# A change to a kernel

A Trainium2 kernel in Tile. Each change is traced through the code before it is run; then its result is given, and at the end why.

## The inputs

From the reference program:

~~~python
D_MODEL = 1024
BATCH = 1
SEQ = 256
DEPTH = 1
GRID_W = 64
CTX_LEN = 256
N_MIXERS = 2
MIXER_DELTA = 0
MIXER_HYENA = 1
N_DELTA_LAYERS = (DEPTH - MIXER_DELTA + N_MIXERS - 1) // N_MIXERS
N_HYENA_LAYERS = (DEPTH - MIXER_HYENA + N_MIXERS - 1) // N_MIXERS
EPS = 1e-6
DN_HEAD_DIM = 128
DN_HEADS = D_MODEL // DN_HEAD_DIM
DN_INNER = DN_HEADS * DN_HEAD_DIM
DN_CONV = 5
DN_CHUNK = 64
DN_CHUNK_LOG2 = 6
DN_PROJ = 4 * DN_INNER + 4 * DN_HEADS
HY_WIDTH = D_MODEL
HY_SHORT = 3
HY_BANDS = 16
HY_EMB = 1 + 2 * HY_BANDS
HY_FF = 64
HY_FAST = 0.3
HY_SLOW = 1.5
HY_TARGET = 1e-2
PEER_HEADS = 8
PEER_NKEYS = 128
PEER_EXPERTS = PEER_NKEYS * PEER_NKEYS
PEER_DK = 256
PEER_TOPK = 16
PEER_BLOCK = 128
DEPTH_2 = 2
D_MIX = D_MODEL
SSD_WIDTH = D_MIX // 2
SSD_HEAD_DIM = 64
SSD_HEADS = SSD_WIDTH // SSD_HEAD_DIM
SSD_GROUPS = 2
SSD_STATE = 64
SSD_CONV = 4
SSD_CONV_DIM = SSD_WIDTH + 2 * SSD_GROUPS * SSD_STATE
SSD_CHUNK = 128
DT_MIN = 0.001
DT_MAX = 0.1
HGRN_WIDTH = D_MIX // 4
def setup_inputs(seed=0):
    out = dict(first_inputs(seed))
    for name, value in second_inputs(seed + 1).items():
        if name != "x":
            out[name + "_2"] = value
    return out
def setup_inputs(seed=0):
    import zlib
    import numpy as np
    out = dict(_drawn_inputs(seed))
    spreads = {}
    factors = {'norm_g': 3.61,
     'dn_norm_g': 5.266,
     'norm_mix_g_2': 3.36,
     'norm_ffn_g_2': 3.298,
     'final_norm_g_2': 2.896,
     'conv_b_2': 6.155,
     'ssd_d_2': 2.807,
     'ssd_norm_g_2': 5.566,
     'hgrn_lower_bounds_2': 6.656,
     'hgrn_norm_g_2': 8.0,
     'b_grp_2': 6.705,
     'b_exp_2': 5.292}
    for name, (base, spread) in spreads.items():
        noise = np.random.default_rng([zlib.crc32(name.encode()), seed]).standard_normal(out[name].shape)
        drawn = base * np.exp(spread * noise) if base else spread * noise
        out[name] = jnp.asarray(drawn.astype(out[name].dtype))
    for name, factor in factors.items():
        out[name] = (out[name] * factor).astype(out[name].dtype)
    return out
~~~

## The kernel

This version passes the check below. Parts that the changes do not touch are left out, as marked.

~~~python
from contextlib import ExitStack
import numpy as np
import concourse.bass as bass
import concourse.tile as tile
from concourse import mybir
F32 = mybir.dt.float32
F32R = mybir.dt.float32r
BF16 = mybir.dt.bfloat16
U32 = mybir.dt.uint32
AF = mybir.ActivationFunctionType
ALU = mybir.AluOpType
PSUM = bass.MemoryType.PSUM
EPS = 1e-6
D = 1024
KC = 8
NH = 8
# ... lines 17 to 21 left out
class Ker:
    def __init__(self, tc, a, out):
        self.tc, self.nc, self.a, self.out = tc, tc.nc, a, out
    def split_w(self, raw, pool, bufs, tag, eng="gpsimd"):
        nc = self.nc
        hi = pool.tile(list(raw.shape), F32R, name=tag + "h", bufs=bufs)
        lo = pool.tile(list(raw.shape), F32R, name=tag + "l", bufs=bufs)
        nc.scalar.activation(hi[:], raw, AF.Copy)
        e = nc.gpsimd if eng == "gpsimd" else nc.vector
        e.tensor_tensor(lo[:], raw, hi[:].bitcast(F32), ALU.subtract)
        return hi, lo
    def mm3(self, out, L, R, first, last):
        mm = self.nc.tensor.matmul
        mm(out, L[0], R[0], start=first, stop=False)
        mm(out, L[0], R[1], start=False, stop=False)
        mm(out, L[1], R[0], start=False, stop=last)
    def consts(self, st):
# ... lines 39 to 60 left out
        self.dram = st.enter_context(tc.tile_pool(name="scr", bufs=1, space=bass.MemoryType.DRAM))
        self.x = cp.tile([128, 2, D], F32, name="x")
    def sm(self, name):
        o, n = self.so[name]
        return self.small[:, o:o + n]
# ... lines 66 to 68 left out
        ps = pp.tile([128, 512], F32, name="adaps")
# ... lines 70 to 96 left out
    def gate_bcast(self, key, chunk, dst):
        t, g = divmod(2 * chunk, 4)
        d = self.ada_rows[key, t][:]
        self.nc.sync.dma_start(dst, bass.AP(tensor=d.tensor, offset=d.offset + g * 512, ap=[[0, 128], [1, 1024]]))
# ... lines 101 to 106 left out
    def norm_T(self, xt, ntile, st_pool, pt, g_cols, sh_cols, dst):
        nc = self.nc
        ss = st_pool.tile([128, ntile], F32, name="nss")
# ... lines 110 to 112 left out
        rs = self.rstd(st_pool, ss[:], ntile, 1.0 / D, EPS, "nrs")
# ... lines 114 to 121 left out
    def delta(self):
        tc, nc, a = self.tc, self.nc, self.a
        st = ExitStack()
        sp = st.enter_context(tc.tile_pool(name="d_s", bufs=1))
# ... lines 126 to 129 left out
        s1 = ExitStack()
        with s1:
            cx = s1.enter_context(tc.tile_pool(name="d_cx", bufs=1))
            pa = s1.enter_context(tc.tile_pool(name="d0_pa", bufs=1, space=PSUM))
            pp = s1.enter_context(tc.tile_pool(name="d0_pp", bufs=2, space=PSUM))
            pt = s1.enter_context(tc.tile_pool(name="d0_pt", bufs=2, space=PSUM))
            self.delta_in(cx, sp, ap_, pa, pp, pt)
        wp = st.enter_context(tc.tile_pool(name="d_w", bufs=2))
        wk = st.enter_context(tc.tile_pool(name="d_k", bufs=1))
        bp = st.enter_context(tc.tile_pool(name="d_b", bufs=1))
        pa = st.enter_context(tc.tile_pool(name="d_pa", bufs=1, space=PSUM))
        pt = st.enter_context(tc.tile_pool(name="d_pt", bufs=2, space=PSUM))
        pd = st.enter_context(tc.tile_pool(name="d_pd", bufs=5, space=PSUM))
        self.wp, self.wk, self.bp, self.pt, self.pd = wp, wk, bp, pt, pd
# ... lines 144 to 175 left out
    def delta_in(self, cx, sp, ap_, pa, pp, pt):
# ... lines 177 to 183 left out
        for s, src in ((0, xt), (1, ct)):
            gc = cx.tile([128, KC], F32, name=f"gcol{s}")
            nc.vector.scalar_tensor_tensor(gc[:], self.col("a", s, 1), 1.0, self.sm("norm_g0"), ALU.add, ALU.mult)
            def dst(k, ps, g, sh, s=s):
                sl = slice(s * 256, s * 256 + 256)
# ... lines 189 to 192 left out
        self.H = (self.hhi, self.hlo)
# ... lines 194 to 196 left out
        ps = pp.tile([128, 512], F32, name="pp")
# ... lines 198 to 230 left out
    def proj(self, ci, ntok):
        nc = self.nc
        raw = self.wp.tile([128, KC, 128], F32, name="dw")
        nc.sync.dma_start(raw[:], self.a["dn_w"][ci])
        W = self.split_w(raw[:], self.wp, 2, "dws")
        ps = self.pd.tile([128, 512], F32, name="pd")
# ... lines 237 to 239 left out
    def conv_silu2(self, ps, ci, ntok):
        nc, wk = self.nc, self.wk
# ... lines 242 to 250 left out
        acc = wk.tile([128, 528], F32, name="cacc", bufs=2)
# ... lines 252 to 268 left out
    def l2(self, tp, nb, extra, dst):
        nc, wk = self.nc, self.wk
        ss = wk.tile([128, 4], F32, name="l2ss", bufs=2)
        junk = wk.tile([128, 128], F32, name="junk")
        for b in range(nb):
            nc.scalar.activation(junk[:], tp[:, b, :], AF.Square, accum_out=ss[:, b:b + 1])
        rs = self.rstd(wk, ss[:, 0:nb], nb, extra, 4 * EPS * extra, "l2rs")
# ... lines 276 to 282 left out
    def gmul(self, out, in0, in1):
        self.nc.gpsimd.tensor_tensor(out, in0, in1, ALU.mult)
    def head_k(self, h, A, a0):
        nc, wk, bp, pd = self.nc, self.wk, self.bp, self.pd
# ... lines 287 to 323 left out
    def head_vq(self, h):
        nc, wk, bp, pd = self.nc, self.wk, self.bp, self.pd
# ... lines 326 to 333 left out
        qT = wk.tile([128, 2, 128], F32, name="qT")
# ... lines 335 to 346 left out
        nc, wk, pd = self.nc, self.wk, self.pd
# ... lines 348 to 391 left out
    def delta_out(self):
        nc, a, wk, wp, bp, pd, pt = self.nc, self.a, self.wk, self.wp, self.bp, self.pd, self.pt
        gs = bp.tile([128, 3, D], F32, name="gs", tag="A")
        for j in range(8):
            raw = wp.tile([128, KC, 128], F32, name="dw")
            nc.sync.dma_start(raw[:], a["dn_w"][24 + j])
            W = self.split_w(raw[:], wp, 2, "dws")
# ... lines 399 to 401 left out
            gT = wk.tile([128, 256], F32, name="gT", tag="w512", bufs=6)
# ... lines 403 to 408 left out
            self.gmul(gj, gj, self.sm("dn_norm_g").unsqueeze(1).to_broadcast([128, 2, 128]))
        yy = bp.tile([128, 2, KC, 256], F32R, name="yy", tag="Y")
        yh, yl = yy[:, 0], yy[:, 1]
        ss = wk.tile([128, 16], F32, name="oss")
        junk = wk.tile([128, 128], F32, name="junk")
        for h in range(NH):
            for b in range(2):
                nc.scalar.activation(junk[:], self.o[:, h, b, :], AF.Square, accum_out=ss[:, h * 2 + b:h * 2 + b + 1])
            rs = self.rstd(wk, ss[:, h * 2:h * 2 + 2], 2, 4.0 / 128, 4 * EPS, "ors")
            y = wk.tile([128, 2, 128], F32, name="yg", tag="w512", bufs=6)
            for b in range(2):
                nc.vector.scalar_tensor_tensor(y[:, b, :], self.o[:, h, b, :], rs[:, b:b + 1],
# ... lines 421 to 425 left out
            nc.scalar.activation(yh[:, h, :], f, AF.Copy)
            nc.vector.tensor_tensor(yl[:, h, :], f, yh[:, h, :].bitcast(F32), ALU.subtract)
        gt = gs[:, 2, :]
        self.gate_bcast("a", 2, gt)
        nc.sync.dma_start(self.x[:], a["x"].rearrange("b (i p) d -> p (b i) d", p=128))
        acc = [pd.tile([128, 512], F32, name="pd") for _ in range(4)]
        for k in range(KC):
            raw = wp.tile([128, D], F32, name="dw")
            nc.sync.dma_start(raw[:], a["dn_w_out"][0, k * 128:(k + 1) * 128, :])
            raw = raw[:].rearrange("p (k c) -> p k c", k=KC)
            W = [w[:].rearrange("p k c -> p (k c)") for w in self.split_w(raw, wp, 2, "dws")]
            for i in range(2):
                for j in range(2):
                    self.mm3(acc[i * 2 + j][:], [y[:, k, i * 128:(i + 1) * 128] for y in (yh, yl)],
                             [w[:, j * 512:(j + 1) * 512] for w in W], k == 0, k == KC - 1)
        self.nw = 6
        self.residual(acc, gt, wk)
        tap(nc, "h1", self.x[:])
    def residual(self, acc, gt, wk):
        nc = self.nc
        for i in range(2):
            for j in range(2):
                sl = slice(j * 512, (j + 1) * 512)
                t = wk.tile([128, 512], F32, name="rest", tag="w512", bufs=self.nw)
                nc.vector.tensor_mul(t[:], acc[i * 2 + j][:], gt[:, sl])
                nc.vector.tensor_add(self.x[:, i, sl], self.x[:, i, sl], t[:])
    def softplus(self, pool, out, x, shape):
        nc = self.nc
        e = pool.tile(shape, F32, name="sp_e")
        s = pool.tile(shape, F32, name="sp_s")
        p = pool.tile(shape, F32, name="sp_p")
# ... lines 457 to 469 left out
    def blk_inverse(self, A, Y):
        nc, bp, wk, pd, pt = self.nc, self.bp, self.wk, self.pd, self.pt
        L = bp.tile([128, 32, 32], F32, name="Lt")
# ... lines 473 to 481 left out
        for j in range(31):
# ... lines 483 to 486 left out
            nc.vector.tensor_tensor(po, L[:, j, j + 1:32].unsqueeze(2).to_broadcast([128, n, m]),
                                    T[:, j, 0:m].unsqueeze(1).to_broadcast([128, n, m]), ALU.mult)
# ... lines 489 to 493 left out
        for q in range(8):
# ... lines 495 to 497 left out
            for v in range(2):
# ... lines 499 to 501 left out
                nc.scalar.activation(P5[lo], ps[lo, :, 0:32], AF.Copy)
            for v in range(2):
# ... lines 504 to 506 left out
                nc.scalar.activation(Y[lo, P0:P0 + 4, hi], ps[lo, :, 32:64], AF.Copy, scale=-1.0)
# ... lines 508 to 511 left out
            nc.scalar.activation(X6[:], tp[0:64, :, 0:64], AF.Copy)
# ... lines 513 to 516 left out
            nc.scalar.activation(P6[:], ps[0:64, :, 0:64], AF.Copy)
            for p in range(4):
                mm(ps[0:64, p, 64:128], X6[:, p, :], P6[:, p, :], start=True, stop=True)
            nc.scalar.activation(Y[0:64, P0:P0 + 4, 64:128], ps[0:64, :, 64:128], AF.Copy, scale=-1.0)
            if q % 2 == 1:
                tp = pt.tile([128, 4, 128], F32, name="tp")
                for p in range(4):
                    nc.tensor.transpose(tp[:, p, :], Y[:, P0 + p, :], self.ident)
                nc.scalar.activation(Y[:, P0:P0 + 4, :], tp[:], AF.Copy)
    def peer(self):
        tc, nc, a = self.tc, self.nc, self.a
        st = ExitStack()
# ... lines 529 to 534 stand in the diff
            gc = wk.tile([128, KC], F32, name="pgc", bufs=1)
            nc.vector.scalar_tensor_tensor(gc[:], self.col("a", 0, 4), 1.0, self.sm("norm_g1"), ALU.add, ALU.mult)
            def dst(k, ps, g, sh):
                t = wk.tile([128, 256], F32, name="pnt", bufs=2)
                nc.vector.tensor_scalar(t[:], ps, g, sh, ALU.mult, ALU.add)
# ... lines 540 to 580 stand in the diff
                fx = wk.tile([128, 2, 16], F32, name="tf")
                for p in range(2):
                    self.top16(sc[:, i, p, :], v[:, p, :], ix[:, p, :], wk, 128)
                nc.gpsimd.tensor_copy(fx[:], ix[:])
                cand = wk.tile([128, 16, 16], F32, name="cand", bufs=1)
                nc.vector.tensor_tensor(cand[:], v[:, 0, :].unsqueeze(2).to_broadcast([128, 16, 16]),
                                        v[:, 1, :].unsqueeze(1).to_broadcast([128, 16, 16]), ALU.add)
                pos = wk.tile([128, 16], U32, name="pos")
                self.top16(cand[:].rearrange("p a b -> p (a b)"), top[:, i, h, :], pos[:], wk, 256)
                ab = wk.tile([128, 2, 16], U32, name="ab")
                abf = wk.tile([128, 2, 16], F32, name="abf")
                nc.vector.tensor_scalar(ab[:, 0, :], pos[:], 4, None, ALU.logical_shift_right)
                nc.vector.tensor_scalar(ab[:, 1, :], pos[:], 15, None, ALU.bitwise_and)
                nc.vector.tensor_copy(abf[:], ab[:])
                for p in range(2):
                    oh = wk.tile([128, 16, 16], F32, name="oh", bufs=1)
                    nc.vector.tensor_tensor(oh[:], iota16.unsqueeze(1).to_broadcast([128, 16, 16]),
# ... lines 598 to 607 stand in the diff
            nc.vector.tensor_reduce(z[:], e[:], mybir.AxisListType.X, ALU.add)
            nc.vector.reciprocal(z[:], z[:])
            nc.vector.tensor_tensor(e[:], e[:], z[:].unsqueeze(2).to_broadcast([128, NH, 16]), ALU.mult)
            tp = pt.tile([128, 4, 128], F32, name="tp")
# ... lines 612 to 630 stand in the diff
        nc.vector.max(v[:, 0:8], src)
        nc.vector.max_index(ix[:, 0:8], v[:, 0:8], src)
# ... lines 633 to 681 stand in the diff
    def rms_rows(self, src, g, wp, wk, dst, tag, bufs):
        nc = self.nc
        ss = wk.tile([128, 2], F32, name="fss")
        junk = wp.tile([128, D], F32, name="fjunk", tag=tag, bufs=bufs)
        for i in range(2):
            nc.scalar.activation(junk[:], src[:, i, :], AF.Square, accum_out=ss[:, i:i + 1])
        rs = self.rstd(wk, ss[:], 2, 1.0 / D, EPS, "frs")
        for i in range(2):
            nc.vector.scalar_tensor_tensor(dst[:, i, :], src[:, i, :], rs[:, i:i + 1], g[:], ALU.mult, ALU.mult)
    def second(self):
        tc, nc, a = self.tc, self.nc, self.a
        st = ExitStack()
        self.cm = st.enter_context(tc.tile_pool(name="l_c", bufs=1))
        self.mw = st.enter_context(tc.tile_pool(name="l_mw", bufs=2))
        c2 = self.cm.tile([128, a["const2"].shape[1]], F32, name="const2")
        nc.sync.dma_start(c2[:], a["const2"])
        self.lmask = [c2[:, i * 128:(i + 1) * 128].bitcast(U32) for i in range(8)]
        self.DM = [c2[:, 1024 + i * 512:1024 + (i + 1) * 512].rearrange("p (h t) -> p h t", h=4) for i in range(2)]
        self.cosT = c2[:, 2048:2112].rearrange("p (i f) -> p i f", i=2)
        self.sinT = c2[:, 2112:2176].rearrange("p (i f) -> p i f", i=2)
        lb = self.sm("hgrn_lb").rearrange("p (l c) -> p l c", l=2)
        t = self.cm.tile([128, 8, 2], F32, name="lbt")
        V = nc.vector
        V.tensor_max(t[:, 0], lb[:, 0], lb[:, 1])
        for l in range(2):
            V.tensor_sub(t[:, 1 + l], lb[:, l], t[:, 0])
        nc.scalar.activation(t[:, 1:3], t[:, 1:3], AF.Exp)
        V.tensor_add(t[:, 3], t[:, 1], t[:, 2])
        V.reciprocal(t[:, 3], t[:, 3])
        for l in range(2):
            V.tensor_mul(t[:, 1 + l], t[:, 1 + l], t[:, 3])
        V.tensor_sub(t[:, 4], t[:, 1], t[:, 1])
        V.tensor_add(t[:, 5], t[:, 1], t[:, 2])
        V.tensor_sub(t[:, 5], t[:, 5], t[:, 1])
        self.fc = self.cm.tile([128, 2, 2, 2], F32, name="fc")
        for l in range(2):
            V.tensor_scalar(self.fc[:, l, 0], t[:, 4 + l], -0.5, 0.5, ALU.mult, ALU.add)
            V.tensor_scalar(self.fc[:, l, 1], t[:, 4 + l], 0.5, 0.5, ALU.mult, ALU.add)
        for l in range(2):
            self.mixer(l)
            self.moe(l)
        with ExitStack() as s1:
            wp = s1.enter_context(tc.tile_pool(name="f_w", bufs=1))
            fg = wp.tile([128, D], F32, name="fg2")
            self.row_bcast(fg[:], a["final_norm_g_2"])
            ot = wp.tile([128, 2, D], F32, name="ot")
            self.rms_rows(self.x, fg, wp, wp, ot, "fj", 1)
            nc.sync.dma_start(self.out.rearrange("b (i p) d -> p (b i) d", p=128), ot[:])
        st.close()
    def mixer(self, l):
        tc, nc, a = self.tc, self.nc, self.a
        st = ExitStack()
        sp = st.enter_context(tc.tile_pool(name="m_s", bufs=1))
        wp = st.enter_context(tc.tile_pool(name="m_w", bufs=2))
        wk = st.enter_context(tc.tile_pool(name="m_k", bufs=2))
        pt = st.enter_context(tc.tile_pool(name="m_pt", bufs=2, space=PSUM))
        pd = st.enter_context(tc.tile_pool(name="m_pd", bufs=6, space=PSUM))
        s2 = sp.tile([128, SM2_W], F32, name="small2")
        nc.sync.dma_start(s2[:], a["small2"][l])
# ... lines 741 to 743 left out
        hh = sp.tile([128, KC, 256], F32R, name="mh")
        hl = sp.tile([128, KC, 256], F32R, name="ml")
        self.mod_norm(key, S2("norm_mix"), 0, hh, hl, wk, pt)
        H = (hh, hl)
        pdt = lambda: pd.tile([128, 512], F32, name="pd")
        def chan(ci):
            raw = wp.tile([128, KC, 128], F32, name="mw")
            nc.sync.dma_start(raw[:], a["w2_c"][l, ci])
            W = self.split_w(raw[:], wp, 2, "mws")
            ps = pdt()
            for k in range(KC):
                self.mm3(ps[:, 0:256], [w[:, k, :] for w in W], [h[:, k, :] for h in H], k == 0, k == KC - 1)
            return ps
        def tokm(gi):
            ps = [pdt() for _ in range(2)]
            for kc in range(4):
                raw = wp.tile([128, 2, 512], F32, name="mw")
                nc.sync.dma_start(raw[:], a["w2_t"][l, gi, kc])
                W = [w[:].rearrange("p k c -> p (k c)").rearrange("p (k c) -> p k c", k=2) for w in
                     self.split_w(raw[:].rearrange("p k c -> p (k c)").rearrange("p (k c) -> p k c", k=KC), wp, 2, "mws")]
                for k in range(2):
                    for i in range(2):
                        self.mm3(ps[i][:], [h[:, kc * 2 + k, i * 128:(i + 1) * 128] for h in H],
                                 [w[:, k, :] for w in W], kc + k == 0, kc * 2 + k == KC - 1)
            return ps
        ymix = sp.tile([128, 2, D], F32, name="ymix")
        with ExitStack() as s3:
            hp = s3.enter_context(tc.tile_pool(name="m_h", bufs=1))
            hg = self.hgrn_scores(l, chan, sp, hp, wk, pd)
        lp = st.enter_context(tc.tile_pool(name="m_l", bufs=1))
        dps = chan(0)
        dtT = wk.tile([8, 256], F32, name="dtT")
        nc.scalar.activation(dtT[:], dps[0:8, 0:256], AF.Copy)
# ... lines 777 to 782 left out
        for i in range(2):
            nc.scalar.activation(vi[:, i, :], g1[i][:, 0:256], AF.Copy)
# ... lines 785 to 790 left out
        for i in range(2):
            nc.scalar.activation(rv[:, i, :], g3[i][:, 0:256], AF.Copy)
# ... lines 793 to 800 left out
        yh, yl = hh, hl
        for k in range(KC):
# ... lines 803 to 806 left out
            nc.scalar.activation(yh[:, k, :], f, AF.Copy)
            nc.vector.tensor_tensor(yl[:, k, :], f, yh[:, k, :].bitcast(F32), ALU.subtract)
        gt = lp.tile([128, D], F32, name="gmix")
        self.gate_bcast(key, 2, gt[:])
        acc = [pdt() for _ in range(4)]
        for k in range(KC):
            raw = wp.tile([128, D], F32, name="mw")
            nc.sync.dma_start(raw[:], a["w_out_2"][l, k * 128:(k + 1) * 128, :])
            W = [w[:].rearrange("p k c -> p (k c)") for w in
                 self.split_w(raw[:].rearrange("p (k c) -> p k c", k=KC), wp, 2, "mws")]
            for i in range(2):
                for j in range(2):
                    self.mm3(acc[i * 2 + j][:], [y[:, k, i * 128:(i + 1) * 128] for y in (yh, yl)],
                             [w[:, j * 512:(j + 1) * 512] for w in W], k == 0, k == KC - 1)
        self.nw = 8
        self.residual(acc, gt, wk)
        tap(nc, f"xm{l}", self.x[:])
        st.close()
    def mod_norm(self, key, gcol, c0, hh, hl, wk, pt):
# ... lines 826 to 828 left out
        def dst(k, ps, g, sh):
            t = wk.tile([128, 256], F32, name="mnt", tag="w256", bufs=4)
            nc.vector.tensor_scalar(t[:], ps, g, sh, ALU.mult, ALU.add)
            nc.scalar.activation(hh[:, k, :], t[:], AF.Copy)
            nc.vector.tensor_sub(hl[:, k, :], t[:], hh[:, k, :].bitcast(F32))
        with ExitStack() as s2:
            n1 = s2.enter_context(self.tc.tile_pool(name="m_n", bufs=1))
            self.norm_T(self.x, 2, n1, pt, gc, self.col(key, 0, c0), dst)
    def silu2(self, dst, src, wk):
        nc = self.nc
        n = src.shape[-1]
        t = wk.tile([128, 512], F32, name="sil", tag="w512", bufs=8)
        nc.scalar.activation(t[:, 0:n], src, AF.Tanh, scale=0.5)
        nc.vector.scalar_tensor_tensor(dst, t[:, 0:n], 1.0, src, ALU.add, ALU.mult)
    def conv4(self, ps, j, sp, wk, S2):
# ... lines 844 to 846 left out
        nc.scalar.activation(z[:, 3:259], ps[:, 0:256], AF.Copy)
        w = S2("conv_w")[:, j * 4:j * 4 + 4]
        acc = wk.tile([128, 256], F32, name="c4a", tag="w256", bufs=4)
        nc.vector.tensor_scalar(acc[:], z[:, 0:256], w[:, 0:1], S2("conv_b")[:, j:j + 1], ALU.mult, ALU.add)
        for t in range(1, 4):
            nc.vector.scalar_tensor_tensor(acc[:], z[:, t:t + 256], w[:, t:t + 1], acc[:], ALU.mult, ALU.add)
        s = sp.tile([128, 256], F32, name=f"xbc{j}")
        self.silu2(s[:], acc[:], wk)
        return s
    def hgrn_scores(self, l, chan, sp, hp, wk, pd):
# ... lines 857 to 878 left out
        acc = sp.tile([128, 2, 2, 2, 128], F32, name="hsc")
# ... lines 880 to 928 left out
    def hgrn_ret_out(self, l, hg, vi, sg, qkT, rv, rg, ymix, sp, wk, pd, S2):
        nc = self.nc
        acc, off = hg
        rs = sp.tile([128, 3, 2, 2, 128], F32, name="rsc")
# ... lines 933 to 941 left out
        for i in range(2):
# ... lines 943 to 953 left out
            ss = wk.tile([128, 8], F32, name="oss")
# ... lines 955 to 963 left out
    def ssd(self, l, dtT, xbc, sz, ymix, sp, wk, pt, pd, S2):
# ... lines 965 to 977 left out
        ps = pd.tile([128, 512], F32, name="pd")
# ... lines 979 to 996 left out
        ps = [pd.tile([128, 3, 128], F32, name="pd") for _ in range(2)]
# ... lines 998 to 1005 left out
        for i in range(2):
# ... lines 1007 to 1032 left out
            ss = wk.tile([128, 2], F32, name="sss")
            junk = wk.tile([128, 256], F32, name="sjunk", tag="w256", bufs=4)
            for g in range(2):
                nc.scalar.activation(junk[:], yf[:, g * 256:g * 256 + 256], AF.Square, accum_out=ss[:, g:g + 1])
            rs = self.rstd(wk, ss[:], 2, 1.0 / 256, 4 * EPS, "srs")
            for g in range(2):
                gs = slice(g * 256, g * 256 + 256)
                nc.vector.scalar_tensor_tensor(ymix[:, i, gs], yf[:, gs], rs[:, g:g + 1], S2("ssd_g")[:, gs],
                                               ALU.mult, ALU.mult)
    def moe(self, l):
        tc, nc, a = self.tc, self.nc, self.a
        st = ExitStack()
        sp = st.enter_context(tc.tile_pool(name="x_s", bufs=1))
        wk = st.enter_context(tc.tile_pool(name="x_k", bufs=2))
# ... lines 1047 to 1050 left out
        gt = sp.tile([128, D], F32, name="gffn")
        self.gate_bcast(key, 5, gt[:])
        wr = sp.tile([128, KC, 36], F32, name="wr")
        nc.sync.dma_start(wr[:], a["w2_r"][l])
        xh = sp.tile([128, 2, D], F32R, name="xh")
        xl = sp.tile([128, 2, D], F32R, name="xl")
# ... lines 1057 to 1060 left out
        W = sp.tile([128, 2, 32], F32, name="Wc")
        R = sp.tile([128, 2, 32], F32, name="Rk")
        cnt = sp.tile([128, 32], F32, name="cnt")
        s1 = ExitStack()
        with s1:
            pt = s1.enter_context(tc.tile_pool(name="x_pt", bufs=2, space=PSUM))
            pr = s1.enter_context(tc.tile_pool(name="x_pr", bufs=2, space=PSUM))
            n1 = s1.enter_context(tc.tile_pool(name="x_n", bufs=1))
            lps = pr.tile([36, 256], F32, name="lps")
            def dst(k, ps, g, s):
# ... lines 1071 to 1073 left out
            xn = self.norm_T(self.x, 2, n1, pt, gc, sh, dst)
            nc.scalar.activation(xh[:], xn[:], AF.Copy)
            nc.vector.tensor_sub(xl[:], xn[:], xh[:].bitcast(F32))
            lt = n1.tile([36, 256], F32, name="lt")
            nc.scalar.activation(lt[:], lps[:], AF.Copy)
# ... lines 1079 to 1082 left out
            nc.vector.tensor_add(lg[:], tp[:, 0:2, 0:36], S2("b_r").unsqueeze(1).to_broadcast([128, 2, 36]))
            tap(nc, f"lg{l}", lg[:])
            for i in range(2):
                self.route(lg[:, i, :], E[:, i, :], W[:, i, :], n1)
# ... lines 1087 to 1096 left out
        tap(nc, f"W{l}", W[:])
# ... lines 1098 to 1104 left out
        self.moe_round(l, xh, xl, R, W, gc, sh, gt, sp, wk)
        if EXTRA_ROUNDS:
            n = nc.values_load(nr[0:1, 0:1], min_val=0, max_val=3)
            with tc.For_i(0, n, 1):
                nc.vector.tensor_scalar(R[:], R[:], -64.0, None, ALU.add)
                self.moe_round(l, xh, xl, R, W, gc, sh, gt, sp, wk)
        tap(nc, f"xo{l}", self.x[:])
        st.close()
    def route(self, lg, E, W, n1):
        nc = self.nc
        V = nc.vector
        t = lambda n, w, dt=F32: n1.tile([128, w], dt, name=n)
        iota = self.sm("iota")
        g8 = t("g8", 8)
        V.memset(g8[:], -3.0e38)
        V.tensor_copy(g8[:, 0:4], lg[:, 0:4])
        m8, i8, gi = t("m8", 8), t("i8", 8, U32), t("gi", 8)
        V.max(m8[:], g8[:])
        V.max_index(i8[:], m8[:], g8[:])
        V.tensor_copy(gi[:], i8[:])
        e4, z = t("e4", 4), t("z4", 2)
        V.tensor_scalar(e4[:], lg[:, 0:4], m8[:, 0:1], None, ALU.subtract)
        nc.scalar.activation(e4[:], e4[:], AF.Exp, accum_out=z[:, 0:1])
        V.reciprocal(z[:, 0:1], z[:, 0:1])
        oh = t("oh4", 4)
        V.tensor_scalar(oh[:], iota[:, 0:4], gi[:, 0:1], None, ALU.is_equal)
        sel = n1.tile([128, 8, 4], F32, name="selg")
        V.tensor_tensor(sel[:], lg[:, 4:36].rearrange("p (g e) -> p e g", g=4), oh[:].unsqueeze(1).to_broadcast([128, 8, 4]),
                        ALU.mult)
        ing = t("ing", 8)
        V.tensor_reduce(ing[:], sel[:], mybir.AxisListType.X, ALU.add)
        V.max(m8[:], ing[:])
        V.max_index(i8[:], m8[:], ing[:])
        ei = t("ei", 8)
        V.tensor_copy(ei[:], i8[:])
        V.scalar_tensor_tensor(ei[:, 0:2], gi[:, 0:1].to_broadcast([128, 2]), 8.0, ei[:, 0:2], ALU.mult, ALU.add)
        w = t("w2", 4)
        V.tensor_scalar(w[:, 0:2], m8[:, 0:2], m8[:, 0:1], None, ALU.subtract)
        nc.scalar.activation(w[:, 0:2], w[:, 0:2], AF.Exp, accum_out=w[:, 2:3])
        V.reciprocal(w[:, 2:3], w[:, 2:3])
        V.tensor_mul(w[:, 2:3], w[:, 2:3], z[:, 0:1])
        V.tensor_scalar(w[:, 0:2], w[:, 0:2], w[:, 2:3], None, ALU.mult)
        a, b = t("ea", 32), t("eb", 32)
        V.tensor_scalar(a[:], iota[:, 0:32], ei[:, 0:1], None, ALU.is_equal)
        V.tensor_scalar(b[:], iota[:, 0:32], ei[:, 1:2], None, ALU.is_equal)
        V.tensor_add(E, a[:], b[:])
        V.tensor_scalar(a[:], a[:], w[:, 0:1], None, ALU.mult)
        V.scalar_tensor_tensor(W, b[:], w[:, 1:2], a[:], ALU.mult, ALU.add)
    def moe_round(self, l, xh, xl, R, W, gc, sh, gt, sp0, wk):
        tc, nc, a = self.tc, self.nc, self.a
        st = ExitStack()
        sp = st.enter_context(tc.tile_pool(name="r_s", bufs=1))
        pw = st.enter_context(tc.tile_pool(name="r_pw", bufs=4, space=PSUM))
        pa = st.enter_context(tc.tile_pool(name="r_pa", bufs=1, space=PSUM))
        acc = [pa.tile([128, 512], F32, name=f"macc{n}") for n in range(4)]
# ... lines 1160 to 1169 stand in the diff
            load(4 * q)
            load(4 * q + 1)
            sel = wk.tile([128, 2, 4, 64], F32R, name="sel")
            sw = wk.tile([128, 2, 4, 64], F32, name="selw")
            for i in range(2):
                nc.vector.tensor_tensor(sel[:, i], iota, R[:, i, 4 * q:4 * q + 4].unsqueeze(2).to_broadcast([128, 4, 64]),
                                        ALU.is_equal)
                self.gmul(sw[:, i], sel[:, i].bitcast(F32),
                          W[:, i, 4 * q:4 * q + 4].unsqueeze(2).to_broadcast([128, 4, 64]))
            xe = wk.tile([128, KC, 256], F32, name="xe")
            for k in range(KC):
                ps = pw.tile([128, 512], F32, name="pw")
                ks = slice(k * 128, (k + 1) * 128)
                for i in range(2):
                    r = sel[:, i].rearrange("p e s -> p (e s)")
# ... lines 1185 to 1187 left out
            for pr in range(2):
# ... lines 1189 to 1210 left out
                nc.scalar.activation(hT[:], tp[:, 0:2, :], AF.Copy)
                ds = wk.tile([128, D], F32, name="ds")
                for n in range(2):
# ... lines 1214 to 1220 left out
                    else:
                        nc.scalar.activation(ds[:, 0:512], ps[:], AF.Copy)
                for i in range(2):
                    for n in range(2):
                        mm(acc[2 * i + n][:], sT[:, i * 128:(i + 1) * 128], ds[:, n * 512:(n + 1) * 512],
                           start=e0 == 0, stop=e0 == 30)
        self.nw = 2
        self.residual(acc, gt, wk)
        st.close()
SMALL = [("norm_g0", 8), ("dn_conv", 120), ("a_log", 16), ("dt_bias", 16), ("dn_norm_g", 128), ("norm_g1", 8), ("iota", 128), ("hgrn_lb", 4)]
# ... lines 1231 to 1240 left out
def layout(inp):
# ... lines 1242 to 1250 left out
    sm = {
# ... lines 1252 to 1254 left out
        "norm_g1": colv(f["norm_g"][0, 1]), "iota": bc(i.astype(np.float32)),
        "hgrn_lb": f["hgrn_lower_bounds_2"].reshape(2, 2, 128).transpose(2, 0, 1).reshape(128, 4),
    }
    o["small"] = c(np.concatenate([sm[n] for n, _ in SMALL], 1))
    for n in ("x", "ctx", "ada_w", "ada_b", "w_ada_2", "b_ada_2", "dn_w_out", "peer_v", "final_g", "w_out_2", "final_norm_g_2"):
        o[n] = f[n]
    o["peer_wq"] = c(f["peer_w_q"][0].reshape(8, 128, 16, 128).transpose(2, 1, 0, 3))
    o["peer_keys"] = c(f["peer_keys"][0].reshape(16, 128, 128).transpose(2, 0, 1))
    o["peer_u"] = c(f["peer_u"][0].reshape(128, 128, 8, 128).transpose(0, 3, 2, 1))
# ... lines 1264 to 1267 left out
    for l in range(2):
# ... lines 1269 to 1275 left out
        s2.append(np.concatenate([d[n] for n, _ in SM2], 1))
# ... lines 1277 to 1291 left out
    st = [1280] + [1544, 1672, 1288, 1416] + [512 + 128 * t for t in range(6)]
# ... lines 1293 to 1296 left out
    gu = np.concatenate([f["w_gate_2"], f["w_up_2"]], -1)
# ... lines 1298 to 1321 left out
~~~

## The check

Each version is built for the chip and then run in the instruction-level simulator with its race detector on. The run must end, and the outputs must be finite and agree with the reference within bounds. A version can fail by a data race, a semaphore race, a deadlock, NaN or inf, wrong values, a read of memory that it has not written, or a refusal by the build. The simulator fills memory that was never written with NaN and refuses most reads of bytes that still belong to an earlier tile. Tile gives a tile its slot at its first write; tiles of one tag take their slots in the order in which the code first writes them, while other ready work may be reordered; a deadlock over slots is found when the kernel is built.

## Change 1, to the kernel above

~~~diff
--- before.py
+++ after.py
@@ -529,6 +529,10 @@
         sp = st.enter_context(tc.tile_pool(name="p_s", bufs=1))
         hh = sp.tile([128, KC, 256], F32R, name="ph")
         hl = sp.tile([128, KC, 256], F32R, name="pl")
+        H = (hh, hl)
+        self.ewp = wp = st.enter_context(tc.tile_pool(name="e_w", bufs=3))
+        self.nraw, self.nspl = 0, 0
+        self.xd = self.dram.tile([128, 2, D], F32, name="xd")
         with ExitStack() as s1:
             wk = s1.enter_context(tc.tile_pool(name="p_n", bufs=1))
             pt = s1.enter_context(tc.tile_pool(name="p_npt", bufs=2, space=PSUM))
@@ -540,41 +544,69 @@
                 nc.scalar.activation(hh[:, k, :], t[:], AF.Copy)
                 nc.vector.tensor_sub(hl[:, k, :], t[:], hh[:, k, :].bitcast(F32))
             self.norm_T(self.x, 2, wk, pt, gc, self.col("a", 0, 3), dst)
+            nc.sync.dma_start(self.xd[:], self.x[:])
         gp = st.enter_context(tc.tile_pool(name="p_G", bufs=1))
         G = gp.tile([128, 128, 256], F32, name="G")
-        with ExitStack() as s1:
-            wk = s1.enter_context(tc.tile_pool(name="p_k", bufs=2))
-            pt = s1.enter_context(tc.tile_pool(name="p_pt", bufs=2, space=PSUM))
-            self.peer_route(s1, wk, pt, (hh, hl), G)
-        with ExitStack() as s1:
-            self.peer_experts(s1, (hh, hl), G)
+        ek = st.enter_context(tc.tile_pool(name="e_k", bufs=1))
+        self.eph = st.enter_context(tc.tile_pool(name="e_ph", bufs=3, space=PSUM))
+        self.eG_, self.eH, self.ek = G, H, ek
+        n = self.peer_route(G)
+        self.peer_experts(st, G, n)
         st.close()
-    def peer_route(self, st, wk, pt, H, G):
+    def rawt(self):
+        n = self.nraw % 3
+        self.nraw += 1
+        if n < 2:
+            return self.x[:, n, :]
+        return self.ewp.tile([128, D], F32, name="raw", bufs=1)[:]
+    def esplit(self, src, eng):
+        raw = self.rawt()
+        self.nc.sync.dma_start(raw if len(src.shape) == 2 else raw.rearrange("p (k c) -> p k c", k=KC), src)
+        return [w[:] for w in self.split_w(raw, self.ewp, 3, "es", eng)]
+    def hidden(self, W):
+        ps = self.eph.tile([128, 256], F32, name="hps")
+        W = [w.rearrange("p (k c) -> p k c", k=KC) for w in W]
+        for k in range(KC):
+            self.mm3(ps[:], [w[:, k, :] for w in W], [x[:, k, :] for x in self.eH], k == 0, k == KC - 1)
+        return ps
+    def utile(self, i, tb, eng):
+        nc, G = self.nc, self.eG_
+        ps = self.hidden(self.esplit(self.a["peer_u"][i], eng))
+        if tb < 256:
+            nc.scalar.activation(G[:, i, tb:256], ps[:, tb:256], AF.Gelu)
+        if tb:
+            h = self.ek.tile([128, 256], F32, name="eh", bufs=1)
+            nc.scalar.activation(h[:, 0:tb], ps[:, 0:tb], AF.Gelu)
+            nc.vector.tensor_mul(G[:, i, 0:tb], h[:, 0:tb], G[:, i, 0:tb])
+    def peer_route(self, G):
         tc, nc, a = self.tc, self.nc, self.a
+        st = ExitStack()
         kp = st.enter_context(tc.tile_pool(name="p_r", bufs=1))
-        ps_p = st.enter_context(tc.tile_pool(name="p_ps", bufs=2, space=PSUM))
-        ps_s = st.enter_context(tc.tile_pool(name="p_ss", bufs=2, space=PSUM))
-        ps_g = st.enter_context(tc.tile_pool(name="p_sg", bufs=2, space=PSUM))
-        top = kp.tile([128, 2, NH, 16], F32, name="top")
-        sel = [kp.tile([128, 2, NH, 16], F32, name=f"sel{p}") for p in range(2)]
+        pt = st.enter_context(tc.tile_pool(name="p_pt", bufs=1, space=PSUM))
+        idT = [kp.tile([128, 256], F32, name=f"idT{p}") for p in range(2)]
+        gT = kp.tile([128, 256], F32, name="gaT")
+        nu = 0
+        s1 = ExitStack()
+        wk = s1.enter_context(tc.tile_pool(name="p_k", bufs=2))
+        ps_s = s1.enter_context(tc.tile_pool(name="p_ss", bufs=2, space=PSUM))
+        top = wk.tile([128, 2, NH, 16], F32, name="top", bufs=1)
+        sel = [wk.tile([128, 2, NH, 16], F32, name=f"sel{p}", bufs=1) for p in range(2)]
         iota16 = self.sm("iota")[:, 0:16]
-        for h in range(NH):
+        scores = {}
+        def query(h):
             ss = ps_s.tile([128, 2, 2, 128], F32, name="ss")
-            kt = wk.tile([128, 2, 128], F32, name="kt")
+            kt = wk.tile([128, 2, 128], F32, name="kt", bufs=1)
             nc.sync.dma_start(kt[:], a["peer_keys"][:, 2 * h:2 * h + 2, :])
             for p in range(2):
-                raw = wk.tile([128, KC, 128], F32, name="qw")
-                nc.sync.dma_start(raw[:], a["peer_wq"][2 * h + p])
-                W = self.split_w(raw[:], wk, 2, "qws")
-                ps = ps_p.tile([128, 256], F32, name="qps")
-                for k in range(KC):
-                    self.mm3(ps[:], [w[:, k, :] for w in W], [x[:, k, :] for x in H], k == 0, k == KC - 1)
-                qT = wk.tile([128, 256], F32, name="qTs")
+                ps = self.hidden(self.esplit(a["peer_wq"][2 * h + p], "gpsimd"))
+                qT = wk.tile([128, 256], F32, name="qTs", bufs=1)
                 nc.scalar.activation(qT[:], ps[:], AF.Copy)
                 for i in range(2):
                     nc.tensor.matmul(ss[:, i, p, :], qT[:, i * 128:(i + 1) * 128], kt[:, p, :], start=True, stop=True)
-            sc = wk.tile([128, 2, 2, 128], F32, name="sc")
-            nc.scalar.activation(sc[:], ss[:], AF.Copy)
+            scores[h] = ss
+        def choose(h):
+            sc = wk.tile([128, 2, 2, 128], F32, name="sc", bufs=1)
+            nc.scalar.activation(sc[:], scores[h][:], AF.Copy)
             for i in range(2):
                 v = wk.tile([128, 2, 16], F32, name="tv")
                 ix = wk.tile([128, 2, 16], U32, name="ti")
@@ -598,10 +630,17 @@
                                             abf[:, p, :].unsqueeze(2).to_broadcast([128, 16, 16]), ALU.is_equal)
                     self.gmul(oh[:], oh[:], fx[:, p, :].unsqueeze(1).to_broadcast([128, 16, 16]))
                     nc.vector.tensor_reduce(sel[p][:, i, h, :], oh[:], mybir.AxisListType.X, ALU.add)
-        idT = [kp.tile([128, 256], F32, name=f"idT{p}") for p in range(2)]
-        gT = kp.tile([128, 256], F32, name="gaT")
+        query(0)
+        query(1)
+        for h in range(NH):
+            choose(h)
+            for _ in range(3):
+                self.utile(nu, 0, "gpsimd")
+                nu += 1
+            if h + 2 < NH:
+                query(h + 2)
         for i in range(2):
-            e = wk.tile([128, NH, 16], F32, name="ge")
+            e = wk.tile([128, NH, 16], F32, name="ge", bufs=1)
             z = wk.tile([128, NH], F32, name="gz")
             nc.vector.tensor_tensor(e[:], top[:, i], top[:, i, :, 0:1].to_broadcast([128, NH, 16]), ALU.subtract)
             nc.scalar.activation(e[:], e[:], AF.Exp)
@@ -612,19 +651,31 @@
             for n, (src, dstT) in enumerate(((sel[0][:, i], idT[0]), (sel[1][:, i], idT[1]), (e[:], gT))):
                 nc.tensor.transpose(tp[:, n, :], src.rearrange("p h s -> p (h s)"), self.ident)
                 nc.vector.tensor_copy(dstT[:, i * 128:(i + 1) * 128], tp[:, n, :])
+        s1.close()
         tap(nc, "idT0", idT[0][:])
         tap(nc, "idT1", idT[1][:])
         tap(nc, "gaT", gT[:])
-        iota = self.sm("iota")
+        wk = st.enter_context(tc.tile_pool(name="p_o", bufs=2))
+        ps_g = st.enter_context(tc.tile_pool(name="p_sg", bufs=2, space=PSUM))
+        iota = self.sm("iota").unsqueeze(1).to_broadcast([128, 4, 128])
         for t0 in range(0, 256, 4):
+            b = lambda t: t[:, t0:t0 + 4].unsqueeze(2).to_broadcast([128, 4, 128])
+            o1 = wk.tile([128, 4, 128], F32, name="o1")
+            o2 = wk.tile([128, 4, 128], F32, name="o2")
+            nc.vector.tensor_tensor(o1[:], iota, b(idT[0]), ALU.is_equal)
+            self.gmul(o1[:], o1[:], b(gT))
+            nc.vector.tensor_tensor(o2[:], iota, b(idT[1]), ALU.is_equal)
             gp = ps_g.tile([128, 4, 128], F32, name="gp")
-            for t in range(t0, t0 + 4):
-                o2 = wk.tile([128, 128], F32, name="o2", bufs=4)
-                nc.vector.tensor_scalar(o2[:], iota, idT[1][:, t:t + 1], None, ALU.is_equal)
-                o1 = wk.tile([128, 128], F32, name="o1", bufs=4)
-                nc.vector.tensor_scalar(o1[:], iota, idT[0][:, t:t + 1], gT[:, t:t + 1], ALU.is_equal, ALU.mult)
-                nc.tensor.matmul(gp[:, t - t0, :], o2[:], o1[:], start=True, stop=True)
-            nc.scalar.activation(G[:, :, t0:t0 + 4].rearrange("p e t -> p t e"), gp[:], AF.Copy)
+            for t in range(4):
+                nc.tensor.matmul(gp[:, t, :], o2[:, t, :], o1[:, t, :], start=True, stop=True)
+            g = G[:, :, t0:t0 + 4].rearrange("p e t -> p t e")
+            nc.vector.tensor_tensor(g[:, :, 0:nu], g[:, :, 0:nu], gp[:, :, 0:nu], ALU.mult)
+            nc.scalar.activation(g[:, :, nu:128], gp[:, :, nu:128], AF.Copy)
+            if t0 % 16 == 12:
+                self.utile(nu, t0 + 4, "gpsimd" if t0 % 32 == 12 else "vector")
+                nu += 1
+        st.close()
+        return nu
     def top16(self, src, v, ix, wk, n):
         nc = self.nc
         s = wk.tile([128, 256], F32, name="mrs", bufs=1)
@@ -633,49 +684,43 @@
         nc.vector.match_replace(s[:, 0:n], v[:, 0:8], src, -3.0e38)
         nc.vector.max(v[:, 8:16], s[:, 0:n])
         nc.vector.max_index(ix[:, 8:16], v[:, 8:16], s[:, 0:n])
-    def peer_experts(self, st, H, G):
+    def peer_experts(self, st, G, nu):
         tc, nc, a = self.tc, self.nc, self.a
-        wp = st.enter_context(tc.tile_pool(name="e_w", bufs=3))
-        wk = st.enter_context(tc.tile_pool(name="e_k", bufs=2))
-        ps_h = st.enter_context(tc.tile_pool(name="e_ph", bufs=2, space=PSUM))
         ps_y = st.enter_context(tc.tile_pool(name="e_py", bufs=1, space=PSUM))
+        wk = st.enter_context(tc.tile_pool(name="e_c", bufs=2))
         acc = [ps_y.tile([128, 512], F32, name=f"y{n}") for n in range(4)]
         NT = 128
-        for i in range(NT):
-            ur = wp.tile([128, KC, 128], F32, name="ur", tag="raw", bufs=4)
-            nc.sync.dma_start(ur[:], a["peer_u"][i])
-            U = self.split_w(ur[:], wp, 3, "es", "gpsimd" if i % 2 else "vector")
-            vr = wp.tile([128, KC, 128], F32, name="vr", tag="raw", bufs=4)
-            nc.sync.dma_start(vr[:].rearrange("p k c -> p (k c)"), a["peer_v"][0, i * 128:(i + 1) * 128, :])
-            V = [w[:].rearrange("p k c -> p (k c)") for w in self.split_w(vr[:], wp, 3, "es", "vector")]
-            ps = ps_h.tile([128, 256], F32, name="hps")
-            for k in range(KC):
-                self.mm3(ps[:], [u[:, k, :] for u in U], [x[:, k, :] for x in H], k == 0, k == KC - 1)
-            h = wk.tile([128, 256], F32, name="eh", bufs=1)
-            nc.scalar.activation(h[:], ps[:], AF.Gelu)
-            nc.vector.tensor_mul(h[:], h[:], G[:, i, :])
+        nv = 0
+        def vtile(i, first, last):
+            V = self.esplit(a["peer_v"][0, i * 128:(i + 1) * 128, :], "vector")
             ch = wk.tile([128, 256], F32R, name="ech")
             cl = wk.tile([128, 256], F32R, name="ecl")
-            nc.vector.tensor_copy(ch[:], h[:])
-            nc.vector.tensor_sub(cl[:], h[:], ch[:].bitcast(F32))
+            nc.vector.tensor_copy(ch[:], G[:, i, :])
+            nc.vector.tensor_sub(cl[:], G[:, i, :], ch[:].bitcast(F32))
             for t in range(2):
                 for d in range(2):
                     self.mm3(acc[2 * t + d][:], [c[:, t * 128:(t + 1) * 128] for c in (ch, cl)],
-                             [v[:, d * 512:(d + 1) * 512] for v in V], i == 0, i == NT - 1)
-        self.after_peer(acc, wp, wk)
+                             [v[:, d * 512:(d + 1) * 512] for v in V], first, last)
+        for i in range(NT):
+            if nu < NT:
+                self.utile(nu, 256, "gpsimd")
+                nu += 1
+            vtile(i, i == 0, i == NT - 1)
+        self.after_peer(acc, self.ewp, self.ek)
     def after_peer(self, acc, wp, wk):
         nc = self.nc
-        gt = wp.tile([128, D], F32, name="gt2", tag="raw", bufs=4)
+        nc.sync.dma_start(self.x[:], self.xd[:])
+        gt = wp.tile([128, D], F32, name="gt2", tag="raw", bufs=1)
         self.gate_bcast("a", 5, gt[:])
         for i in range(2):
             for j in range(2):
                 sl = slice(j * 512, (j + 1) * 512)
-                t = wp.tile([128, 512], F32, name="rest", tag="raw", bufs=4)
+                t = wp.tile([128, 512], F32, name="rest", tag="raw", bufs=1)
                 nc.vector.tensor_mul(t[:], acc[i * 2 + j][:], gt[:, sl])
                 nc.vector.tensor_add(self.x[:, i, sl], self.x[:, i, sl], t[:])
-        fg = wp.tile([128, D], F32, name="fg", tag="raw", bufs=4)
+        fg = wp.tile([128, D], F32, name="fg", tag="raw", bufs=1)
         self.row_bcast(fg[:], self.a["final_g"])
-        self.rms_rows(self.x, fg, wp, wk, self.x, "raw", 4)
+        self.rms_rows(self.x, fg, wp, wk, self.x, "raw", 1)
         tap(nc, "x1", self.x[:])
     def row_bcast(self, dst, row):
         self.nc.sync.dma_start(dst, bass.AP(tensor=row.tensor, offset=row.offset, ap=[[0, 128], [1, D]]))
@@ -1160,10 +1205,12 @@
         mm = nc.tensor.matmul
         iota = self.sm("iota")[:, 0:64].unsqueeze(1).to_broadcast([128, 4, 64])
         wt = {}
+        mw2 = st.enter_context(tc.tile_pool(name="r_mw", bufs=2))
         def load(e):
-            gu = self.mw.tile([128, KC, 512], F32, name="wgu")
+            mw = mw2 if e % 4 >= 2 else self.mw
+            gu = mw.tile([128, KC, 512], F32, name="wgu")
             nc.sync.dma_start(gu[:], a["w2_gu"][l, e])
-            dn = self.mw.tile([128, 2, D], F32, name="wdn")
+            dn = mw.tile([128, 2, D], F32, name="wdn")
             nc.sync.dma_start(dn[:], a["w2_d"][l, e])
             wt[e] = (gu, dn)
         for q in range(8):
~~~

### Trace

1. The hunks in order.
   - `peer`: opens `e_w` (bufs=3) early, sets counters `nraw`, `nspl`, and adds DRAM tile `xd` [128,2,1024]. After `norm_T` it stores `self.x` to `xd`. `e_k` (bufs=1) and the PSUM pool `e_ph` (bufs=3) now sit around routing and experts.
   - New `rawt`, `esplit`, `hidden`, `utile`: raw weights rotate over `x[:,0,:]`, `x[:,1,:]` and one tile `raw` with bufs=1. Splits use `esh`/`esl`, and GELU results go into `G`.
   - `peer_route`: queries run two heads ahead and three `utile` calls run per head. The one-hots become batched `o1`/`o2`, and `G` is filled by a multiply for the first `nu` rows and a copy for the rest.
   - `peer_experts`: `vtile` plus the remaining `utile` calls, with accumulators `y0`..`y3`.
   - `after_peer`: reloads `x` from `xd`; `gt2`, `rest`, `fg` and `fjunk` all use tag `raw`, with bufs changed from 4 to 1.
   - `moe_round`: a second weight pool `r_mw` for e % 4 >= 2.

2. Does the use of `self.x` as scratch lose the residual? `nc.sync.dma_start(self.xd[:], self.x[:])` follows `norm_T`'s reads. The first `rawt` gives n=0, hence `x[:,0,:]`, and the DMA writing it comes after the store in program order. Tile records that write-after-read and orders it. The reload `nc.sync.dma_start(self.x[:], self.xd[:])` is ordered after the store through `xd` and after the last split that read `x`. The Trainium skill says that two DMAs on one queue are not ordered by the queue and need a completion wait; the dependency recorded on `xd` supplies that wait.

3. Shapes in `esplit`: `peer_u[i]` is [128,8,128], so `len(src.shape)` is 3 and `raw` is viewed as (k c) with k=8. `peer_v` rows are [128,1024] and use `raw` directly. `split_w` makes `esh`/`esl` as [128,1024], and `hidden` views them with k=8 again. Every consumer gets matching shapes.

4. Does `G` hold the right product? Before the token loop, `nu` runs 0..23, eight heads times three, with tb=0, so `G[:, i, 0:256]` receives GELU for i < 24. First trip, t0=0: rows 0..23 are multiplied in place by `gp[:, :, 0:24]`, and rows 24..127 are copied. At t0=12 the condition holds, tb=16: row 24 gets GELU in tokens 16..255, and its tokens 0..15 become `h` times the copied gate. Then nu=25, and t0=16 multiplies rows 0..24. Middle trip, t0=124: 124 % 16 = 12, nu is 24+7=31, tb=128, and the same split occurs. Last trip, t0=252: tb=256, the `tb < 256` branch is skipped, and row 39 is multiplied whole. `return nu` gives 40. Each (row, token) is written before it is read and receives exactly one gate factor.

5. `peer_experts`: at i=0, nu=40, `utile(40, 256, ...)`, then `vtile(0)`. At i=87, nu=127 is the final `utile`. For i=88..127 only `vtile` runs. Row i is always complete before `vtile(i)`, since row i+40, or from i=88 on the last row, 127, is done before it. The accumulation flags are `i == 0` and `i == NT - 1`, each accumulator in a full bank of its own. The values close.

6. Engines. `nc.vector.tensor_tensor(g[:, :, 0:nu], g..., gp..., ALU.mult)` has one SBUF and one PSUM input; the Trainium skill's PSUM page allows a VectorE instruction at most one tensor input from PSUM, so this is legal. The GpSimd calls (`gmul` on `o1`, the split subtract) touch SBUF only.

7. PSUM banks. Routing: `e_ph` 3, `p_pt` 1, `p_ss` 2, making 6; then `p_sg` 2 replaces `p_ss`, again 6. Experts: 3 + 4 = 7. All fit 8. For SBUF, `e_w` falls from 16+24 KiB to 4+24 KiB, held through routing beside `G` (128 KiB) and `ph`/`pl` (16 KiB); the routing pools add roughly 14 KiB, so the peak stays under the old experts peak of about 189 KiB from the same items.

8. Can the score tiles stall? `p_ss` has two slots. `query(0)`, `query(1)` take both; `choose(0)` copies `ss` out to `sc` before `query(2)` writes the third. The slot is released by then, and no loop arises.

9. Tag `raw` during the weight stream: every third `rawt` call writes a new `raw` tile into the single slot. The earlier one's last readers are the two split instructions, which need nothing from the new tile, so the rotation proceeds.

10. Tag `raw` in `after_peer`, where bufs is now 1 and `wp` is `self.ewp`, the same pool. `gt2` is first written by `gate_bcast` and takes the only slot. Then `t = wp.tile([128, 512], F32, name="rest", tag="raw", bufs=1)` is first written by `nc.vector.tensor_mul(t[:], acc[i * 2 + j][:], gt[:, sl])`. Does `gt2` let go before that write? Its readers are the four `tensor_mul` instructions, and the first of those is the very instruction that needs the slot. `rest` waits for the release of `gt2`; that release waits for a multiply that cannot start without `rest`. The first trip, i=0, j=0, already closes the cycle. With four slots the old code gave `gt2` one and `rest` another. The new line giving the slot count is printed, so nothing hidden decides this.

11. A second instance follows in `rms_rows`, called with tag "raw" and bufs 1. `fg` occupies the slot after `row_bcast`. `fjunk` is first written by the Square activation and needs that slot. `fg` is read last by `scalar_tensor_tensor(... rs ..., g[:] ...)`, whose `rs` comes from the sums that the Square writes. It is the same kind of cycle.

12. `moe_round`: `mw = mw2 if e % 4 >= 2 else self.mw` adds 2 × (16+8) = 48 KiB. Its printed tiles stay well below the limit with `G` closed; the loads of e = 4q+2, 4q+3 lie in left-out lines.

13. Forecast: the data flow through `G`, `x` and `xd` holds up, but the single `raw` slot is demanded while its holder is still an operand. That is certain on every schedule and is met when the slots are assigned at build time. A deadlock over slots is expected.

Verdict before the run: it deadlocks (chance of passing: 3 in 100).

### Result

The version deadlocked.

~~~text
DeadlockException: Deadlock detected!
Tile rest_14223 (needed by I-14224, InstTensorTensor from kernel.py::719) is waiting for a slot of tag 'raw' of pool 'e_w' (bufs=1); all of that tag's slots are held by gt2_14221.
Tile mw_14662 (needed by I-14663, InstDMACopy from kernel.py::796) is waiting for a slot of tag 'mw' (without tag= or offset=, a tile's tag is its name) of pool 'm_w' (bufs=2); all of that tag's slots are held by mw_14452, mw_14484.
Tile mwsh_14454 (needed by I-14456, InstActivation from kernel.py::29) is waiting for a slot of tag 'mwsh' (without tag= or offset=, a tile's tag is its name) of pool 'm_w' (bufs=2); all of that tag's slots are held by mwsh_14382, mwsh_14418.
If the tiles on a line above must be live at the same time, raise bufs= for their tag or give some of them another tag.
  line 1365, in kernel: with tile.TileContext(nc) as tc:
~~~

## Trying a fix

Step 10 found this: rest_14223, needed by the multiply I-14224, waits for the one 'raw' slot of e_w (bufs=1), held by gt2_14221. Step 11's fg and fjunk share the slip. Both pairs need two slots; pool e_c, opened after routing closes, has room for them.

~~~diff
--- before.py
+++ after.py
@@ -707,19 +707,19 @@
                 nu += 1
             vtile(i, i == 0, i == NT - 1)
-        self.after_peer(acc, self.ewp, self.ek)
+        self.after_peer(acc, wk, self.ek)
     def after_peer(self, acc, wp, wk):
         nc = self.nc
         nc.sync.dma_start(self.x[:], self.xd[:])
-        gt = wp.tile([128, D], F32, name="gt2", tag="raw", bufs=1)
+        gt = wp.tile([128, D], F32, name="gt2", tag="raw", bufs=2)
         self.gate_bcast("a", 5, gt[:])
         for i in range(2):
             for j in range(2):
                 sl = slice(j * 512, (j + 1) * 512)
-                t = wp.tile([128, 512], F32, name="rest", tag="raw", bufs=1)
+                t = wp.tile([128, 512], F32, name="rest", tag="raw", bufs=2)
                 nc.vector.tensor_mul(t[:], acc[i * 2 + j][:], gt[:, sl])
                 nc.vector.tensor_add(self.x[:, i, sl], self.x[:, i, sl], t[:])
-        fg = wp.tile([128, D], F32, name="fg", tag="raw", bufs=1)
+        fg = wp.tile([128, D], F32, name="fg", tag="raw", bufs=2)
         self.row_bcast(fg[:], self.a["final_g"])
-        self.rms_rows(self.x, fg, wp, wk, self.x, "raw", 1)
+        self.rms_rows(self.x, fg, wp, wk, self.x, "raw", 2)
         tap(nc, "x1", self.x[:])
     def row_bcast(self, dst, row):
~~~

gt2 keeps one slot while the rest tiles take turns in the other; later fg and fjunk hold one each, so both cycles open. The two slots add 8 KiB to e_c, which makes 28 + 128 + 16 + 1 + 12 = 185 KiB for the experts, under the old 189. The waits on m_w look like followers, since the mixer needs x. A fault in the left-out lines around r_mw could still show. Chance of passing: 88 in 100.

The patched version passed the check.

The pass confirms that two slots of `raw` in `e_c` open both cycles; the `m_w` waits went away with `mixer` untouched, so they were followers. The patch cures the fault, though it was not run on a chip. It gives up the single slot shared with the weight stream, and `fg` loads only after the fourth multiply has read `gt2`. No run tested the `fg` and `fjunk` half alone.

## Why change 1 failed

A tile's slot is freed only after its last use, so a tile whose first write is that use, or has to come before it, needs a slot of its own. The rule comes from how Tile assigns slots, and the build's message names the same remedy, a larger `bufs=` or another tag. Before the change `bufs=4` protected these lines.

On a chip. The build stops while the instructions are being ordered, so no program exists and nothing reaches a chip.

The trace in hindsight. The forecast was right, and step 10 decided it.

Step 7's "add roughly 14 KiB" is short: `p_r` and `p_k` come to 3,072 + 12,224 = 15,296 B, about 14.9 KiB before padding. The comparison still holds: 16 + 128 + 28 + 14.9 + 1 for `eh` is about 187.9 KiB against 189.

Step 11's second cycle, `fg` against `fjunk`, stands in the failing code but was not reported on its own.

Step 12 gives no sum for its "well below the limit", and tiles in left-out lines share the space, so the step does not show that the pools fit. The patched version leaves `r_mw` in place and passes, so the pools fit, though the pass does not show by how much.

To carry over. When a change lowers `bufs=` on a shared tag, list the tiles of that tag that are live together: a new tile can never get a slot if every slot of the tag is held by an older tile that is still to be used by the instruction that first writes the new one, or by one that depends on it.
